# A change to a kernel

A Trainium2 kernel in raw Bass. Each change is traced through the code before it is run; then its result is given, and at the end why.

## The inputs

From the reference program:

~~~python
D_MODEL = 1024
BATCH = 1
SEQ = 512
DEPTH = 1
CHUNK = 64
EPS = 1e-6
NEG_BIG = -1e30
HG_HEADS = 8
HG_DK = 128
HG_DV = 128
HG_QK = HG_HEADS * HG_DK
HG_W = HG_HEADS * HG_DV
ML_HEADS = 4
ML_DQK = 128
ML_DV = 256
ML_CONV = 4
ML_QK = ML_HEADS * ML_DQK
ML_W = ML_HEADS * ML_DV
MB_HEADS = 16
MB_P = 64
MB_GROUPS = 4
MB_N = 128
MB_CONV = 4
MB_W = MB_HEADS * MB_P
MB_CONV_DIM = MB_W + 2 * MB_GROUPS * MB_N
D_FF = 2816
FFN_CONV = 3
N_BRANCH = 3
IN_SPLITS = (HG_QK, HG_QK, HG_W, HG_W,
             2 * ML_QK, ML_W, 2 * ML_HEADS, ML_W,
             MB_W, MB_CONV_DIM, MB_HEADS,
             N_BRANCH * D_MODEL)
N_IN = sum(IN_SPLITS)
MIX_WIDTH = D_MODEL
CONV_WIDTH = MIX_WIDTH // 2
ATTN_HEADS = 8
HEAD_DIM = (MIX_WIDTH - CONV_WIDTH) // ATTN_HEADS
ATTN_WIDTH = ATTN_HEADS * HEAD_DIM
CONV_K = 3
DILATED_CONFIGS = ((128, 1), (512, 4), (2048, 16))
Q_BLOCK = 128
NUM_BUCKETS = 32
MAX_DISTANCE = 1024
NEG = -1e30
_drawn_inputs = setup_inputs
def setup_inputs(seed=0):
    out = dict(first_inputs(seed))
    for name, value in second_inputs(seed + 1).items():
        if name != "x":
            out[name + "_2"] = value
    return out
def setup_inputs(seed=0):
    import zlib
    import numpy as np
    out = dict(_drawn_inputs(seed))
    spreads = {}
    factors = {'hg_norm_g': 3.139,
     'ml_conv_b': 8.0,
     'ml_norm_g': 3.362,
     'mb_conv_b': 3.597,
     'ffn_conv_b': 3.73,
     'conv_b_2': 8.0,
     'q_norm_w_2': 8.0,
     'k_norm_w_2': 8.0,
     'rel_bias_2': 2.771}
    for name, (base, spread) in spreads.items():
        noise = np.random.default_rng([zlib.crc32(name.encode()), seed]).standard_normal(out[name].shape)
        drawn = base * np.exp(spread * noise) if base else spread * noise
        out[name] = jnp.asarray(drawn.astype(out[name].dtype))
    for name, factor in factors.items():
        out[name] = (out[name] * factor).astype(out[name].dtype)
    return out
~~~

## The kernel

This version passes the check below. Parts that the changes do not touch are left out, as marked.

~~~python
from contextlib import ExitStack
import numpy as np
import concourse.bass as bass
from concourse import mybir
P = 128
T = 512
NB = T // P
D = 1024
KT = D // P
F32 = mybir.dt.float32
F32R = mybir.dt.float32r
U32 = mybir.dt.uint32
# ... lines 13 to 18 left out
D_FF = 2816
NF = D_FF // P
# ... lines 21 to 36 left out
J_DN = J_UP + 2 * NF
# ... lines 38 to 76 left out
def build(nc, slabs, x, par_d, const_d, onehot_d, bias_scratch, out):
    with ExitStack() as ctx:
        start = -(-nc.sbuf_base // 64) * 64
        def arena(at):
            pos = [at]
            def take(name, shape, dt=F32):
                n = 4
                for s in shape[1:]:
                    n *= s
                pos[0] = -(-pos[0] // 64) * 64
                t = nc.alloc_sbuf_tensor_at(name, shape, dt, offset=pos[0])
                pos[0] += n
                assert pos[0] <= nc.sbuf_usable_end, (name, pos[0])
                return t
            return take, pos
        sb, sb_pos = arena(start)
        raw_at = -(-sb_pos[0] // 64) * 64
        raw = sb("raw", [P, 4, KT, P])
        wl = arena(raw_at)[0]("wl", [P, 4, KT, P], F32R)
        wh = sb("wh", [P, 4, KT, P], F32R)
        xT = sb("xT", [P, KT, T])
        con_at = -(-sb_pos[0] // 64) * 64
        con = sb("con", [P, K_SELI + 4 * T])
        par = sb("par", [P, N_PAR])
        zero = sb("zero", [P, 1])
        tick = sb("tick", [P, 1])
        gg = sb("gg", [P, KT])
        lbc = sb("lbc", [P, 8])
        lbm = sb("lbm", [P, 8])
        lbt = sb("lbt", [P, 3, 8])
        sb_pos[0] = -(-sb_pos[0] // 64) * 64
        y_at = sb_pos[0]
        yh = sb("yh", [P, KT, T], F32R)
        yl = sb("yl", [P, KT, T], F32R)
        h_at = sb_pos[0]
        hh = sb("hh", [P, KT, T], F32R)
        hl = sb("hl", [P, KT, T], F32R)
        area = sb_pos[0]
        mx, mx_pos = arena(area)
        mixed = mx("mixed", [P, KT, T])
        unit_at = mx_pos[0]
        unit = [mx(f"unit{i}", [P, 6, T]) for i in range(2)]
        gbuf = arena(unit_at)[0]("gbuf", [P, KT, T])
        csh = mx("csh", [P, T], F32R)
        cs = mx("cs", [P, T], F32R)
        selr = mx("selr", [P, P], F32R)
        acol = mx("acol", [P, NB, ML_HEADS])
        dtc = mx("dtc", [P, NB, MB_HEADS])
        ncc = mx("ncc", [P, NB, MB_HEADS])
        totb = mx("totb", [P, NB, MB_HEADS])
        dend = mx("dend", [P, 6, MB_HEADS])
        scratch = mx_pos[0]
        psum = [ctx.enter_context(nc.psum_tensor(f"bank{i}", [P, T], F32)) for i in range(8)]
# ... lines 130 to 136 stand in the diff
            hg_s hg_o hg_sq hg_ss hg_rs hg_y hg_hi hg_lo
            ml_silu ml_tanh ml_nm ml_tr ml_v ml_dx ml_ex ml_qk ml_pt ml_num ml_nm2 ml_ps ml_em ml_h ml_dn ml_sq ml_sa ml_ss
            ml_rs ml_y ml_hi ml_lo
            mb_silu mb_tr mb_xd mb_cb mb_nm mb_dx mb_ex mb_pt mb_ym mb_y mb_sq mb_sa mb_ss mb_rs mb_hi mb_lo
            g_tanh g_acc o_hi o_lo up_c up_s1 up_s2 up_sg up_a up_hi up_lo
            cv_z cv_c cv_y cv_hi cv_lo
            at_silu at_sq at_ss at_tr at_rs at_v at_n at_nh at_nl at_s at_l at_mx at_ex at_sum at_p at_pt at_o at_y
            at_hi at_lo out_sum out_ev0 out_ev1 out_dma""".split()
        S = {n: ctx.enter_context(nc.semaphore(n)) for n in names}
        slab_in = [ctx.enter_context(nc.semaphore(f"slab_in{i}")) for i in range(4)]
        acc_free = [S["acc_free0"], S["acc_free1"]]
        def cc(k, n=P):
            return con[:, k:k + n]
        ident, ones, clampm = cc(K_ID), cc(K_ONES), cc(K_CLAMP)
        def pc(name, i=0):
            if isinstance(i, int):
                return par[:, PAR[name] + i:PAR[name] + i + 1]
            return par[:, bass.ds(i + PAR[name], 1)]
        def tile_of(buf, f):
            if isinstance(f, int):
                return buf[:, f, :]
            return buf[:, bass.ds(f, 1), :].rearrange("p a t -> p (a t)")
        def turned(ap):
            return ap.rearrange("p (b t) -> p b t", b=NB)[:, :, ::-1]
        def even_odd(ap):
            v = ap.rearrange("p (a b t) -> p a b t", b=2, t=P)
            return v[:, :, 0, :], v[:, :, 1, ::-1]
        def slots(ap):
            return [ap[:, k * 2 * P:(k + 1) * 2 * P].rearrange("p (a t) -> p a t", t=P) for k in range(2)]
        def dims(t, first, *steps):
            return bass.AP(tensor=t, offset=first, ap=[list(t[:, :].ap[0])] + [list(s) for s in steps if s[1] > 1])
        def lefts(t, h):
            return dims(t, 0, (2 * P + h, 2), (2 * h, P // h), (1, h))
        def rights(t, h):
            return dims(t, h, (2 * P - h, 2), (2 * h, P // h), (1, h))
        def decay(h, left):
            n = P // h
            t, at = (f1, 0) if h == 1 else (ft, F_AT[h])
            return dims(t, at + (not left), (2 * n + 1 if left else 2 * n - 1, 2), (2, n), (0, h))
        def blk(ap, b, n=1):
            return ap[:, b * P:(b + n) * P]
        def stage(at=scratch):
            return arena(at)[0]
        pr = stage()
        xs = pr("xs", [P, NB, D])
        xn = pr("xn", [P, NB, D])
        xq = pr("xq", [P, D])
        x_ss = pr("x_ss", [P, NB, 2])
        sb_end = scratch + 18 * 4 * T + 64
        nr_at = h_at + NF * 4 * T
        nr, nr_pos = arena(nr_at)
        sqn = [nr(f"sqn{i}", [P, T]) for i in range(2)]
        rsn_at = nr_pos[0]
        rsn = nr("rsn", [P, T])
        htn = [nr(f"htn{i}", [P, T]) for i in range(2)]
        ro = stage(y_at)
        oneh = ro("oneh", [P, W_LINE])
        wrow = ro("wrow", [AT_HEADS, W_LINE])
        onr = arena(-(-sb_end // 64) * 64)[0]("onr", [P, P], F32R)
        hg = stage()
        e0, e1, f1, ft, kk, k1, q1 = (hg(f"hg{i}", [P, T]) for i in range(7))
        at2 = [hg(f"hga{i}", [P, T]) for i in range(2)]
        zq = [hg(f"hgq{i}", [P, T]) for i in range(4)]
        zk = [hg(f"hgk{i}", [P, T // 2]) for i in range(3)]
        dp = hg("hgp", [P, 3 * P * 2])
        dph = hg("hgph", [P, 3 * P * 2], F32R)
        dpl = arena(scratch + 13 * 4 * T + 3 * 2 * T)[0]("hgpl", [P, 3 * P * 2], F32R)
        F_AT = {2 * h: T - T // h for h in (1, 2, 4, 8, 16, 32, 64)}
        SLOT = (0, 2, 1, 3)
        LEVELS = (0, 0, 0, 0, 1, 3, 4)
        MERGED = (0, 0, 0, 1, 4, 5, 6)
        hm = stage(area)
        sqh, rsh, yth, vt = (hm(f"hgm{i}", [P, T]) for i in range(4))
        sql, sqr = (arena(area + i * 4 * T)[0](f"hgs{i}", [P, T], F32R) for i in range(2))
        kt_ = hm("hgkt", [P, 3 * P])
        st_ = hm("hgst", [P, 3 * P])
        ml = stage()
        m_e = ml("m_e", [P, 1280])
        m_p = ml("m_p", [P, 1280])
        m_ps = ml("m_ps", [P, T])
        m_v = ml("m_v", [P, NB, 2 * P])
        m_em, m_dn, m_rd, m_rs = (ml(f"m_{i}", [P, T]) for i in range(4))
        m_h = ml("m_h", [P, 2, T])
        m_sq = ml("m_sq", [P, 2, T])
        mb = stage()
        s_e = mb("s_e", [P, 1280])
        s_p = [mb(f"s_p{i}", [P, 1280]) for i in range(2)]
        s_x = mb("s_x", [P, NB, 4, 64])
        s_y = mb("s_y", [P, 2, T])
        s_sq = mb("s_sq", [P, 2, T])
        s_rs = mb("s_rs", [P, T])
        gs = stage()
        tg = [gs(f"tg{i}", [P, T]) for i in range(2)]
        tm = gs("tm", [P, T])
        rz, r1, r2, r3, r4, r5, ra = (gs(f"row{i}", [P, T]) for i in range(7))
        cum = gs("cum", [P, T])
        rdg = gs("rdg", [P, NB, MB_HEADS])
        rac = gs("rac", [P, 1])
        nr_end = nr_pos[0]
# ... lines 236 to 246 stand in the diff
        cv = stage(con_at + 4 * K_SELI)
        c_u, c_b, c_y, c_z = (cv(f"c_{i}", [P, T]) for i in range(4))
        a_l = [sec(f"a_l{i}", [P, T]) for i in range(4)]
        a_qh = sec("a_qh", [P, T], F32R)
        an = stage(area)
        a_rs = an("a_rs", [P, 2, T])
        a_pt = [an(f"a_pt{i}", [P, T]) for i in range(2)]
        a_sq = an("a_sq", [P, 2, T])
        a_kh = sec("a_kh", [P, T], F32R)
        late = stage(rsn_at)
        a_ql = late("a_ql", [P, T], F32R)
        a_kl = late("a_kl", [P, T], F32R)
        a_v = sec("a_v", [P, NB, P])
        a_st = sec("a_st", [P, 8, 3])
        rr, a_y = sqn
        os_ = [[t[:, :] for t in a_l], [au[0][:, b, :] for b in range(NB)]]
        OFF = {0: (512, 384), 2: (896, 128), 1: (1024, 256)}
        block = ctx.enter_context(nc.Block())
        def filled(eng, j0, it=None, k=0):
            eng.wait_ge(acc_free[j0 % 2], lin(j0 // 2 + 1, it, k // 2))
        @block.sync
        def _(sp):
            def load(slot, j, use):
                wait(sp, S["slab_used"], use)
                src = slabs[bass.ds(j, 1)] if not isinstance(j, int) else slabs[j:j + 1]
                sp.dma_start(raw[:, slot:slot + 1].rearrange("p a k f -> p a (k f)"),
                             src.rearrange("a p n -> p a n")).then_inc(slab_in[slot], 16)
            for b in range(NB):
                sp.dma_start(xs[:, b, :], x.rearrange("a (b p) d -> p (a b) d", p=P)[:, b, :]
                             ).then_inc(S[f"x_in{b}"], 16)
            for j in range(4):
                load(j, j, 0)
# ... lines 279 to 290 left out
        def _(pool):
# ... lines 292 to 295 left out
            def slab_lo(i):
                pool.tensor_tensor(slab(wl, i), slab(raw, i), slab(wh, i).bitcast(F32), ALU.subtract
# ... lines 298 to 300 left out
                pool.tensor_tensor(slab(wh, j), slab(raw, j), zero[:, 0:1].broadcast_to([P, KT * P]), ALU.add
                                   ).then_inc(S["pre_hi"], 1)
                pool.wait_ge(S["pre_hi"], j + 1)
                slab_lo(j)
            with pool.Fori(1, N_SLABS // 4) as it:
                for i in range(4):
                    pool.wait_ge(S["slab_hi"], it * 4 + (i - 3))
                    slab_lo(i)
            for j in range(N_SLABS // 4 * 4, N_SLABS):
                pool.wait_ge(S["slab_hi"], j - 3)
                slab_lo(j % 4)
        @block.tensor
        def _(pe):
            mm = pe.matmul
            def project(j0, it=None, k=0, src=(hh, hl), n=KT, base=0, t0=None, first=True, last=True,
                        ready=(), order=()):
                t0 = j0 if t0 is None else t0
                bank, s = acc[t0 % 2], j0 % 4
                pe.wait_ge(S["slab_split"], lin(j0 + 1, it, k))
                if first:
                    wait(pe, acc_free[t0 % 2], lin(t0 // 2, it, k // 2))
                order = order or range(n)
                for i, b in enumerate(order):
                    if ready:
                        pe.wait_ge(*ready[i])
                    xh, xl = src[0][:, base + b, :], src[1][:, base + b, :]
                    mm(bank[:, :], wh[:, s, b, :], xh, start=first and i == 0, stop=False)
                    mm(bank[:, :], wh[:, s, b, :], xl, start=False, stop=False)
                    ins = mm(bank[:, :], wl[:, s, b, :], xh, start=False, stop=last and i == len(order) - 1)
                if len(order) == n or last:
                    ins.then_inc(S["slab_used"], 1)
            def on_all(bank, c, sem):
                w = selr[:, c:c + 1].broadcast_to([P, P])
# ... lines 334 to 345 stand in the diff
                for g in range(2):
                    k = 2 * b + g
                    wait(pe, S["pro_x"], k - 5)
                    for f in range(4):
                        ins = pe.transpose(blk(psum[2 + k % 6], f), xs[:, b, (4 * g + f) * P:(4 * g + f + 1) * P],
                                           ident)
                    ins.then_inc(S["pro_raw"], 1)
            def turn_in(f):
                if f < 4:
                    pe.wait_ge(S["pro_x"], f + 3)
                elif f < 6:
                    pe.wait_ge(S["pro_xa"], f - 3)
                else:
                    pe.wait_ge(S["nrm_lo"], f - 5)
                for b in range(NB):
                    pe.wait_ge(S["pro_n"], b + 1)
                    ins = pe.transpose(blk(psum[2 + (8 + f) % 6], b), xn[:, b, f * P:(f + 1) * P], ident)
                ins.then_inc(S["pro_tr"], 1)
            for f in range(6):
                turn_in(f)
            for f in range(KT):
                project(J_HG, order=(f,), first=f == 0, last=f == KT - 1, ready=[(S["nrm_lo"], f + 1)])
                if f < 2:
                    turn_in(6 + f)
            for i in range(1, 4):
                project(J_HG + i)
            pe.wait_ge(S["params_in"], 16)
            pe.wait_ge(S["masks_in"], 16)
            pe.wait_ge(S["onr_set"], 1)
            pe.wait_ge(S["onehot_in"], 16)
            for c, bank in ((0, b7), (1, b5)):
                mm(bank[0:AT_HEADS, :], par[:, PAR["rel"]:PAR["rel"] + AT_HEADS], oneh[:, c * T:(c + 1) * T],
                   start=True, stop=True).then_inc(S["wb_mm"], 1)
            def sum_all(bank, h, l, sem):
                mm(bank[:, :], onr[:, :], h, start=True, stop=False)
                mm(bank[:, :], onr[:, :], l, start=False, stop=True).then_inc(sem, 1)
            def row_sums():
# ... lines 383 to 385 left out
                for b in range(NB):
                    pe.transpose(blk(b6, b), blk(cum, b), ident)
                for b in range(NB):
                    ins = pe.transpose(blk(b7, b), blk(r5, b), ident)
                ins.then_inc(S["row_mm"], 1)
            def row_ends():
                pe.wait_ge(S["row_done"], 4)
                mm(b5[:, 0:NB * MB_HEADS], ones, rdg[:, :, :].rearrange("p b h -> p (b h)"),
# ... lines 394 to 409 left out
            def hg_half(s, u, p, j0, it):
                U = unit[p]
                before = not isinstance(u, int) or u > 0
                if s == 2:
# ... lines 414 to 417 left out
                    mm(b5[:, :], onr[:, :], dph[:, 0:T], start=True, stop=False)
                    mm(b5[:, :], onr[:, :], dpl[:, 0:T], start=False, stop=True)
                    mm(b4[:, 0:2 * P], onr[:, :], dph[:, T:T + 2 * P], start=True, stop=False)
                    mm(b4[:, 0:2 * P], onr[:, :], dpl[:, T:T + 2 * P], start=False, stop=True
# ... lines 422 to 447 left out
            def hg_out(u, p):
# ... lines 449 to 453 left out
                for b in range(NB):
                    k = SLOT[b]
                    ins = mm(blk(b6, k), blk(vt, k), blk(at2[p], k), start=True, stop=b == 0)
                    if b:
                        ins = mm(blk(b6, k), blk(st_, b - 1), blk(q1, k), start=False, stop=True)
                ins.then_inc(S["hg_o"], 1)
            def hg_sum(u):
# ... lines 461 to 463 left out
                sum_all(b7, sqr[:, :], sql[:, :], S["hg_ss"])
            def ml_part(part, u):
                p = u % 2
                U, j = unit[p], ml_slab(u)
                if part == 0:
# ... lines 469 to 476 left out
                    for v in range(2):
                        filled(pe, j + 2 + v)
                        for b in range(NB):
                            ins = pe.transpose(blk((b6, b7)[v], b), blk(U[:, 2 + v, :], b), ident)
# ... lines 481 to 492 left out
                elif part == 2:
# ... lines 494 to 497 left out
                    for bank, w in ((b6, lambda b: m_v[:, b, 0:P]), (b7, lambda b: m_v[:, b, P:2 * P])):
# ... lines 499 to 505 left out
                    mm(b5[:, :], ones, m_ps[:, :], start=True, stop=True).then_inc(S["ml_num"], 1)
                    on_all(b2, ROW_F + u, S["ml_nm2"])
            def ml_finish(u):
                pe.wait_ge(S["ml_sa"], u + 1)
                mm(b3[:, :], ones, m_sq[:, 0, :], start=True, stop=True).then_inc(S["ml_ss"], 1)
# ... lines 511 to 518 left out
            def mb_values(g, h):
# ... lines 520 to 522 left out
                bank = (b6, b7)[h // 2]
# ... lines 524 to 531 left out
            def mb_start(g):
# ... lines 533 to 539 left out
                for i in range(2):
                    for b in range(2):
                        for v in range(2):
                            ins = pe.transpose(blk((b6, b7)[i], 2 * b + v), blk(U[:, 2 + v, :], 2 * i + b), ident)
# ... lines 544 to 552 left out
            def mb_finish(g):
# ... lines 554 to 556 left out
                mm(b5[:, :], ones, s_sq[:, 0, :], start=True, stop=True).then_inc(S["mb_ss"], 1)
# ... lines 558 to 637 left out
            project(J_UP, src=(yh, yl), ready=[(S["nrm_lo"], KT + 1 + b) for b in range(KT)])
# ... lines 639 to 641 left out
            with pe.Fori(1, NF // 2) as it:
# ... lines 643 to 649 left out
            for i in range(4):
                if i == 1:
                    late_sums(2)
                project(J_AT + i, src=(yh, yl), t0=J_AT - DN_SHIFT + i,
                        ready=[(S["nrm_lo"], 2 * KT + 1 + b) for b in range(KT)] if i == 0 else ())
            def head_rows(hd):
                return slice(64 * hd, 64 * hd + 64)
            def at_scores(q, t):
                wait(pe, S["at_l"], 8 * t + 2 * q)
                for k, (a, b) in enumerate(((a_qh, a_kh), (a_qh, a_kl), (a_ql, a_kh))):
                    for hd in range(2):
                        r = head_rows(hd)
                        ins = mm((b5, b6)[hd][:, :], a[r, q * P:(q + 1) * P], b[r, :], start=k == 0, stop=k == 2)
# ... lines 663 to 671 left out
            def at_values(q, t):
# ... lines 673 to 676 left out
                for b in range(NB):
                    for hd in range(2):
                        r = head_rows(hd)
                        ins = mm(b7[r, q * P:(q + 1) * P], a_v[:, b, r], blk(a_pt[hd], b),
# ... lines 681 to 683 left out
            def at_sums(t):
                for i in range(2):
                    pe.wait_ge(S["at_sq"], 2 * t + i + 1)
                    wait(pe, S["at_l"], 8 * t)
                    mm((b5, b6)[i][:, :], cc(K_BD), a_sq[:, i, :], start=True, stop=True).then_inc(S["at_ss"], 1)
# ... lines 689 to 732 left out
            out_banks = ((acc[1], acc[0], b4, b5), (b6, b2, b3, b7))
            def out_free(g, b):
                if b == 0 and g == 0:
                    pe.wait_ge(S["x2_done"], 9)
# ... lines 737 to 755 left out
        def _(act):
# ... lines 757 to 761 left out
            def slab_hi(j, it=None, k=0):
                i = j % 4
                act.wait_ge(slab_in[i], lin(16 * (j // 4 + 1), it, 4 * k))
                A(wh[:, i].rearrange("p k f -> p (k f)"), raw[:, i].rearrange("p k f -> p (k f)"), ACT.Copy
                  ).then_inc(S["slab_hi"], 1)
            act.dma_start(con[:, 0:K_BD], const_d[:, 0:K_BD]).then_inc(S["ident_in"], 16)
            act.dma_start(par[:, :], par_d).then_inc(S["params_in"], 16)
            exp_tables()
            def norm_in():
                for b in range(NB):
                    ss, rs = x_ss[:, b, 0:1], x_ss[:, b, 1:2]
                    act.wait_ge(S[f"x_in{b}"], 16)
                    wait(act, S["pro_sq"], b)
                    A(xq[:, :], xs[:, b, :], ACT.Square, accum_out=ss).then_inc(S["pro_sq"], 1)
                    act.wait_ge(S["pro_sq"], b + 1)
                    A(rs, ss, ACT.Ln, scale=1.0 / D, bias=EPS).then_inc(S["pro_rs"], 1)
                    act.wait_ge(S["pro_rs"], 2 * b + 1)
                    A(rs, rs, ACT.Exp, scale=-0.5).then_inc(S["pro_rs"], 1)
                for g in range(2):
                    act.wait_ge(S["pro_raw"], 7 + g)
                    A(xT[:, 4 * g:4 * g + 4, 3 * P:], psum[2 + g][:, :].rearrange("p (f t) -> p f t", f=4), ACT.Copy
                      ).then_inc(S["pro_xa"], 1)
                act.wait_ge(S["params_in"], 16)
                for f in range(KT):
                    act.wait_ge(S["pro_tr"], f + 1)
                    A(hh[:, f, :], psum[2 + (8 + f) % 6][:, :], ACT.Identity, scale=pc("norm1", f)
                      ).then_inc(S["nrm_hi"], 1)
                    if f == 3:
                        act.dma_start(con[:, K_BD:N_CONST], const_d[:, K_BD:]).then_inc(S["masks_in"], 16)
                        act.dma_start(oneh[:, :], onehot_d).then_inc(S["onehot_in"], 16)
            def late_squares(m):
                for f in range(KT):
                    if m == 2:
                        for c in range(3):
                            slab_hi(J_DN + 3 * f + c + 3)
                    act.wait_ge(S["nrm_h"], 8 * (m - 1) + f + 1)
# ... lines 798 to 809 stand in the diff
                act.wait_ge(S["nrm_rs"], 2 * m - 1)
                A(rsn[:, :], rsn[:, :], ACT.Exp, scale=-0.5).then_inc(S["nrm_rs"], 1)
            norm_in()
            act.wait_ge(S["lb_step"], 1)
            A(lbt[:, 1, :], lbt[:, 0, :], ACT.Exp).then_inc(S["lb_step"], 1)
            def bias_out():
                for c, bank in ((0, b7), (1, b5)):
                    act.wait_ge(S["wb_mm"], c + 1)
                    A(wrow[:, c * T:(c + 1) * T], bank[0:AT_HEADS, :], ACT.Copy).then_inc(S["wb_ev"], 1)
                act.wait_ge(S["wb_ev"], 2)
                act.dma_start(bias_scratch, wrow[:, :]).then_inc(S["wb_out"], 16)
            def copy_out(j0, dst, it=None, k=0, bank=None):
                act.wait_ge(S["slab_used"], lin(j0 + 1, it, k))
                A(dst, acc[j0 % 2][:, :], ACT.Copy).then_inc(acc_free[j0 % 2], 1)
            def copy_turned(j0, dst, it=None, k=0):
                act.wait_ge(S["slab_used"], lin(j0 + 1, it, k))
                (a, b), (c, d) = even_odd(acc[j0 % 2][:, :]), slots(dst)
                A(c, a, ACT.Copy)
                A(d, b, ACT.Copy).then_inc(acc_free[j0 % 2], 1)
            def hg_keep(j, u):
                h = 1 << j
                act.wait_ge(S["hg_z"], u * 16 + (2 + 2 * j))
                wait(act, S["hg_c"], u * 14 + 2 * j)
                wait(act, S["hg_lv"], u * 7 + LEVELS[j])
                if j:
                    A(dims(zk[j % 3], 0, (h, 2), (2 * h, P // h), (1, h)), lefts(k1, h), ACT.Copy
                      ).then_inc(S["hg_c"], 1)
                if j == 3:
                    act.wait_ge(S["hg_pd"], u * 2 + 2)
                if j == 6:
                    wait(act, S["hg_o"], u * 1)
                A(lefts(zq[(j + 1) % 4] if j < 6 else q1, h), lefts(zq[j % 4], h), ACT.Copy).then_inc(S["hg_c"], 1)
                if j == 0:
                    wait(act, S["hg_tr"], u * 2)
                    A(rights(k1, h), rights(kk, h), ACT.Copy).then_inc(S["hg_c"], 1)
# ... lines 845 to 860 left out
            def hg_square(u):
# ... lines 862 to 864 left out
                A(sqr[:, :], b6[:, :], ACT.Square).then_inc(S["hg_sq"], 1)
                A(sqh[:, :], b6[:, :], ACT.Square).then_inc(S["hg_sq"], 1)
            def hg_round(u):
                act.wait_ge(S["hg_pd"], u * 2 + 2)
                wait(act, S["hg_lv"], u * 7 - 5)
                A(dph[:, :], dp[:, :], ACT.Copy).then_inc(S["hg_ph"], 1)
            def hg_rms(u):
                act.wait_ge(S["hg_ss"], u + 1)
                wait(act, S["hg_y"], u * 3)
                A(rsh[:, :], b7[:, :], ACT.Ln, scale=1.0 / P, bias=EPS).then_inc(S["hg_rs"], 1)
                act.wait_ge(S["hg_rs"], u * 2 + 1)
                A(rsh[:, :], rsh[:, :], ACT.Exp, scale=-0.5).then_inc(S["hg_rs"], 1)
            def hg_hi(u):
                act.wait_ge(S["hg_y"], u * 3 + 3)
                A(tile_of(yh, u), yth[:, :], ACT.Copy).then_inc(S["hg_hi"], 1)
            def hg_part(part, u, U, j0, nxt, it):
# ... lines 881 to 895 left out
                elif part == 2:
# ... lines 897 to 903 left out
                    A(vt[:, :], b4[:, :], ACT.Copy).then_inc(S["hg_v"], 1)
# ... lines 905 to 907 left out
                else:
# ... lines 909 to 916 left out
                    A(kt_[:, :], b5[:, 0:3 * P], ACT.Copy).then_inc(S["hg_kt"], 1)
# ... lines 918 to 927 left out
            def ml_part(part, u):
                p = u % 2
                U, j = unit[p], ml_slab(u)
                if part == 0:
# ... lines 932 to 951 left out
                    for v in range(2):
                        act.wait_ge(S["ml_tr"], 2 * u + v + 1)
                        wait(act, S["ml_num"], 3 * u)
                        A(m_v[:, :, v * P:(v + 1) * P], (b6, b7)[v][:, :].rearrange("p (b d) -> p b d", b=NB),
                          ACT.Copy).then_inc(S["ml_v"], 1)
# ... lines 957 to 972 left out
            def ml_hi(u):
                for v in range(2):
# ... lines 975 to 977 left out
                    A(yh[:, 2 * u + v, :], m_h[:, v, :], ACT.Copy, scale=0.5).then_inc(S["ml_hi"], 1)
# ... lines 979 to 1004 left out
            def mb_hi(g):
                for v in range(2):
# ... lines 1007 to 1009 left out
                    A(yh[:, 2 * g + v, :], s_y[:, v, :], ACT.Copy).then_inc(S["mb_hi"], 1)
# ... lines 1011 to 1049 left out
            for f in range(KT):
# ... lines 1051 to 1055 left out
                if f == 6:
                    act.wait_ge(S["row_mm"], 1)
                    A(ra[:, :], b4[:, :], ACT.Copy).then_inc(S["row_ev"], 1)
# ... lines 1059 to 1122 left out
            for f in range(KT):
                act.wait_ge(S["g_acc"], KT + f + 1)
                A(hh[:, f, :], mixed[:, f, :], ACT.Copy, scale=0.5).then_inc(S["o_hi"], 1)
# ... lines 1126 to 1130 left out
            def up_scale(v, p, it):
                filled(act, J_UP + 2 * p + v, it, 4)
                A((f_g, f_v)[v][p][:, :], f_t[v][:, :], ACT.Identity,
                  scale=pc("fcw", lin(3 * NF * v + 3 * p + 2, it, 6)), bias=pc("fcb", lin(p + NF * v, it, 2))
                  ).then_inc(S["up_c"], 1)
                slab_hi(J_UP + 2 * p + v + 3, it, 4)
            def up_hi(p, it):
                act.wait_ge(S["up_a"], lin(p + 1, it, 2))
                A(tile_of(fh, lin(p, it, 2)), f_s[p % 2][:, :], ACT.Copy).then_inc(S["up_hi"], 1)
# ... lines 1140 to 1148 left out
            with act.Fori(1, NF // 2) as it:
                up_pair(it)
            up_hi(NF - 1, None)
# ... lines 1152 to 1158 left out
            act.wait_ge(S["lt_step"], 2)
            A(sqn[0][:, :], sqn[1][:, :], ACT.Ln, scale=1.0 / D, bias=EPS).then_inc(S["nrm_rs"], 1)
            act.wait_ge(S["nrm_rs"], 5)
            A(sqn[0][:, :], sqn[0][:, :], ACT.Exp, scale=-0.5).then_inc(S["nrm_rs"], 1)
# ... lines 1163 to 1170 left out
            def at_copy(n):
                act.wait_ge(S["at_tr"], n + 1)
                wait(act, S["at_o"], n - 1)
                A(a_pt[n % 2][:, :], (b2, b3)[n % 2][:, :], ACT.Copy).then_inc(S["at_pt"], 1)
            def at_hi(t):
                act.wait_ge(S["at_y"], t + 1)
                A(hh[:, 4 + t, :], a_y[:, :], ACT.Copy).then_inc(S["at_hi"], 1)
# ... lines 1178 to 1180 left out
            def cv_hi(t):
                act.wait_ge(S["cv_y"], 5 * t + 5)
                A(hh[:, t, :], c_y[:, :], ACT.Copy).then_inc(S["cv_hi"], 1)
            at_squares(0)
            slab_hi(J_AT + 6)
            for n in range(2 * AT_HEADS):
# ... lines 1187 to 1194 left out
                if part == 0:
                    for i in range(2):
                        act.wait_ge(S["at_ss"], 3 * t + i + 1)
                        wait(act, S["at_n"], 2 * t)
                        A(a_rs[:, i, :], (b5, b6)[i][:, :], ACT.Ln, scale=1.0 / AT_DH, bias=EPS
# ... lines 1200 to 1205 left out
                if part == 0:
                    act.wait_ge(S["at_ss"], 3 * t + 3)
                    wait(act, S["at_o"], 8 * t)
                    A(a_v[:, :, :].rearrange("p b d -> p (b d)"), b4[:, :], ACT.Copy).then_inc(S["at_v"], 1)
# ... lines 1210 to 1216 left out
                      accum_out=a_st[:, i, 1:2]).then_inc(S["at_ex"], 1)
                if t < 3:
                    slab_hi(nxt + 4)
                if part == 3:
                    silu_tables()
                    if t < 3:
                        at_squares(t + 1)
            cv_silu(3)
            at_copy(30)
            at_copy(31)
            slab_hi(J_O2 + 3)
            cv_hi(3)
            at_hi(3)
            for i in range(4, 7):
                slab_hi(J_O2 + i)
            for g in range(2):
                for b in (0, 2):
                    act.wait_ge(S["out_sum"], 3 * g + b + 1)
                    A(os_[g][b], (acc[1], None, b4, None, b6, None, b3)[4 * g + b][:, :], ACT.Copy
                      ).then_inc(S["out_ev0"], 1)
                    if g == 0 and b == 0:
                        slab_hi(J_O2 + 7)
        @block.vector
        def _(dve):
            TT, TS, STT = dve.tensor_tensor, dve.tensor_scalar, dve.scalar_tensor_tensor
            for b in range(NB):
                for g in range(2):
                    if b < 3:
                        dve.wait_ge(S["pro_raw"], 2 * b + g + 1)
                        dve.tensor_copy(xT[:, 4 * g:4 * g + 4, b * P:(b + 1) * P],
                                        psum[2 + 2 * b + g][:, :].rearrange("p (f t) -> p f t", f=4)
                                        ).then_inc(S["pro_x"], 1)
# ... lines 1249 to 1256 stand in the diff
            for f in range(KT):
                dve.wait_ge(S["nrm_hi"], f + 1)
# ... lines 1259 to 1264 stand in the diff
            dve.wait_ge(S["lb_step"], 2)
            dve.reciprocal(lbt[:, 2, :], lbt[:, 1, :]).then_inc(S["lb_step"], 1)
            dve.wait_ge(S["lb_step"], 3)
            TT(lbt[:, 0, :], lbt[:, 1, :], lbt[:, 2, :], ALU.mult).then_inc(S["lb_step"], 1)
            dve.wait_ge(S["lb_step"], 4)
            TT(lbc[:, :], lbt[:, 0, :], lbt[:, 0, :], ALU.subtract).then_inc(S["lb_step"], 1)
            dve.wait_ge(S["lb_step"], 5)
            TS(lbm[:, :], lbc[:, :], -1.0, 1.0, ALU.mult, ALU.add).then_inc(S["lb_step"], 1)
            dve.wait_ge(S["lb_step"], 6)
            step = [0]
            def row(ins):
                step[0] += 1
                ins.then_inc(S["row_step"], 1)
                dve.wait_ge(S["row_step"], step[0])
            def clamp_f(j0, dst, it=None):
                dve.wait_ge(S["slab_used"], lin(j0 + 1, it, 8))
                (a, b), (c, d) = even_odd(acc[j0 % 2][:, :]), slots(dst)
                TS(c, a, -40.0, None, ALU.max)
                TS(d, b, -40.0, None, ALU.max).then_inc(acc_free[j0 % 2], 1)
            def hg_forget(u):
                dve.wait_ge(S["hg_f"], u + 1)
                wait(dve, S["hg_z"], u * 16 - 12)
                wait(dve, S["hg_t"], u * 7 - 6)
                c = slice(u, u + 1) if isinstance(u, int) else bass.ds(u, 1)
                TS(f1[:, :], e0[:, :], lbm[:, c], lbc[:, c], ALU.mult, ALU.add).then_inc(S["hg_k"], 1)
            def hg_first(u, U):
                dve.wait_ge(S["hg_k"], u + 1)
                wait(dve, S["hg_lv"], u * 7 - 2)
                wait(dve, S["hg_c"], u * 14 - 4)
                wait(dve, S["hg_z"], u * 16)
                wait(dve, S["hg_pd"], u * 2)
                TS(kk[:, :], f1[:, :], -1.0, 1.0, ALU.mult, ALU.add).then_inc(S["hg_z"], 1)
                dve.wait_ge(S["hg_silu"], u * 2 + 1)
                TT(zq[0][:, :], U[:, HG_Q, :], f1[:, :], ALU.mult).then_inc(S["hg_z"], 1)
            for i in range(2):
                dve.tensor_copy(at2[i][:, :], zero[:, 0:1].broadcast_to([P, T])).then_inc(S["lb_step"], 1)
            dve.wait_ge(S["lb_step"], 8)
# ... lines 1302 to 1318 left out
            def rows_part(f):
# ... lines 1320 to 1346 left out
                elif f == 6:
# ... lines 1348 to 1355 left out
                    STT(cs[:, :], csh[:, :].bitcast(F32), cc(K_AGAIN, 1), r3[:, :], ALU.mult, ALU.subtract
                        ).then_inc(S["rnm_done"], 1)
                elif f == 7:
                    dve.wait_ge(S["row_mm"], 2)
                    TS(ncc[:, :, :], cols(b6, MB_HEADS), -1.0, None, ALU.mult).then_inc(S["row_done"], 1)
                    dve.tensor_copy(dtc[:, :, :], cols(b7, MB_HEADS)).then_inc(S["row_done"], 1)
# ... lines 1362 to 1419 left out
            def hg_rest(u):
                dve.wait_ge(S["hg_ph"], u + 1)
                dve.wait_ge(S["hg_pd"], u * 2 + 2)
                TT(dpl[:, :], dp[:, :], dph[:, :].bitcast(F32), ALU.subtract).then_inc(S["hg_pl"], 1)
            def hg_sum_rest(u):
                dve.wait_ge(S["hg_sq"], u * 2 + 2)
                TT(sql[:, :], sqh[:, :], sqr[:, :].bitcast(F32), ALU.subtract).then_inc(S["hg_sl"], 1)
# ... lines 1427 to 1457 left out
            def hg_y(u, U):
# ... lines 1459 to 1461 left out
                (a, b), (c, d), (e, f) = slots(b6[:, :]), slots(rsh[:, :]), even_odd(yth[:, :])
# ... lines 1463 to 1467 left out
            def hg_lo(u):
                dve.wait_ge(S["hg_hi"], u + 1)
                dve.wait_ge(S["hg_y"], u * 3 + 3)
                TT(tile_of(yl, u), yth[:, :], tile_of(yh, u).bitcast(F32), ALU.subtract).then_inc(S["hg_lo"], 1)
# ... lines 1472 to 1545 left out
            def ml_part(part, u):
# ... lines 1547 to 1568 left out
                elif part == 2:
# ... lines 1570 to 1581 left out
                    for v in range(2):
                        TT(m_h[:, v, :], (b6, b7)[v][:, :], m_rd[:, :], ALU.mult).then_inc(S["ml_h"], 1)
# ... lines 1584 to 1586 left out
            def ml_end(u):
# ... lines 1588 to 1597 left out
                for v in range(2):
                    dve.wait_ge(S["ml_hi"], 2 * u + v + 1)
                    dve.wait_ge(S["ml_y"], 4 * u + 4)
                    STT(yl[:, 2 * u + v, :], m_h[:, v, :], 0.5, yh[:, 2 * u + v, :].bitcast(F32),
                        ALU.mult, ALU.subtract).then_inc(S["ml_lo"], 1)
# ... lines 1603 to 1617 left out
            def mb_xdt(g):
                wait(dve, S["mb_ym"], 4 * g)
                for i in range(2):
                    dve.wait_ge(S["mb_tr"], 2 * g + i + 1)
                    TT(s_x[:, 2 * i:2 * i + 2], (b6, b7)[i][:, :].rearrange("p (b h d) -> p b h d", b=2, h=4),
                       dtc[:, 2 * i:2 * i + 2, 4 * g:4 * g + 4].unsqueeze(3).broadcast_to([P, 2, 4, 64]), ALU.mult
                       ).then_inc(S["mb_xd"], 1)
            def mb_y(g):
# ... lines 1626 to 1630 left out
                for v in range(2):
                    STT(s_y[:, v, :], U[:, 2 + v, :], pc("mbd", 2 * g + v), (b6, b7)[v][:, :],
# ... lines 1633 to 1642 left out
            def mb_lo(g):
                for v in range(2):
                    dve.wait_ge(S["mb_hi"], 2 * g + v + 1)
                    dve.wait_ge(S["mb_y"], 6 * g + 4 + v + 1)
                    TT(yl[:, 2 * g + v, :], s_y[:, v, :], yh[:, 2 * g + v, :].bitcast(F32), ALU.subtract
# ... lines 1648 to 1675 left out
                mb_y(g)
                mb_norm(g)
            mb_lo(MB_GROUPS - 1)
            with dve.Fori(0, KT // 4) as it:
                for f in range(4):
                    t = J_G2 + KT + f
                    fo = it * 4 + f
                    dve.wait_ge(S["slab_used"], it * 4 + (t + 1))
                    dve.wait_ge(S["g_tanh"], it * 4 + (f + 1))
                    dve.wait_ge(S["g_acc"], it * 4 + (f + KT))
                    STT(tm[:, :], tile_of(gbuf, fo), 1.0, acc[t % 2][:, :], ALU.add, ALU.mult
                        ).then_inc(acc_free[t % 2], 1)
                    filled(dve, t, it, 4)
                    TT(tile_of(mixed, fo), tile_of(mixed, fo), tm[:, :], ALU.add).then_inc(S["g_acc"], 1)
                    dve.wait_ge(S["o_hi"], it * 4 + (f + 1))
                    STT(tile_of(hl, fo), tile_of(mixed, fo), 0.5, tile_of(hh, fo).bitcast(F32),
                        ALU.mult, ALU.subtract).then_inc(S["o_lo"], 1)
            def add_residual(j0, used, m):
                for f in range(KT):
                    t = j0 + f
                    dve.wait_ge(S["slab_used"], used(f))
                    TT(xT[:, f, :], xT[:, f, :], acc[t % 2][:, :], ALU.add).then_inc(acc_free[t % 2], 1)
                    filled(dve, t)
                    if f >= 2:
                        dve.wait_ge(S["nrm_hi"], 8 * m + f - 1)
                        dve.wait_ge(S["nrm_lo"], 8 * m + f - 1)
                    TS(htn[f % 2][:, :], xT[:, f, :], pc("norm2", f) if m == 1 else gg[:, f:f + 1], None, ALU.mult
                       ).then_inc(S["nrm_h"], 1)
                    for q in range(m):
                        if f >= 2:
                            add_squares(m, f - 1, q)
                    dve.wait_ge(S["nrm_h"], 8 * (m - 1) + f + 1)
# ... lines 1708 to 1717 stand in the diff
            dve.wait_ge(S["nrm_rs"], 2)
            def up_leave(v, p, it):
                j0 = J_UP + 2 * p + v
                dve.wait_ge(S["slab_used"], lin(j0 + 1, it, 4))
                wait(dve, S["up_s2"], lin(2 * p + v - 1, it, 4))
                TT(f_t[v][:, :], acc[j0 % 2][:, :], rsn[:, :], ALU.mult).then_inc(acc_free[j0 % 2], 1)
            def up_conv(v, p, it):
                w0 = lin(3 * NF * v + 3 * p, it, 6)
                d, n = (f_g, f_v)[v][p % 2], lin(2 * p + v + 1, it, 4)
                filled(dve, J_UP + 2 * p + v, it, 4)
                dve.wait_ge(S["up_c"], n)
                STT(d[:, 1:], f_t[v][:, 0:T - 1], pc("fcw", w0 + 1), d[:, 1:], ALU.mult, ALU.add
                    ).then_inc(S["up_s1"], 1)
                dve.wait_ge(S["up_s1"], n)
                STT(d[:, 2:], f_t[v][:, 0:T - 2], pc("fcw", w0), d[:, 2:], ALU.mult, ALU.add
                    ).then_inc(S["up_s2"], 1)
            def up_join(p, it):
                dve.wait_ge(S["up_sg"], lin(p + 1, it, 2))
                dve.wait_ge(S["up_s2"], lin(2 * p + 2, it, 4))
                s = f_s[p % 2][:, :]
                TT(s, s, f_v[p % 2][:, :], ALU.mult).then_inc(S["up_a"], 1)
            def up_low(p, it):
                dve.wait_ge(S["up_hi"], lin(p + 1, it, 2))
                j = lin(p, it, 2)
                TT(tile_of(fl, j), f_s[p % 2][:, :], tile_of(fh, j).bitcast(F32), ALU.subtract
                   ).then_inc(S["up_lo"], 1)
            def up_pair(it):
                for p in range(2):
                    more = p or it is not None
                    up_leave(0, p, it)
                    if more:
                        up_conv(1, p - 1, it)
# ... lines 1750 to 1755 left out
            with dve.Fori(1, NF // 2) as it:
                up_pair(it)
            up_conv(1, NF - 1, None)
            up_join(NF - 1, None)
            up_low(NF - 1, None)
            add_residual(J_DN, lambda f: J_DN + 3 * f + 3, 2)
            dve.wait_ge(S["nrm_rs"], 4)
            dve.wait_ge(S["lt_ss"], 3)
            TT(sqn[1][:, :], rsn[:, :], rsn[:, :], ALU.mult).then_inc(S["lt_step"], 1)
            dve.wait_ge(S["lt_step"], 1)
            TT(sqn[1][:, :], sqn[1][:, :], b7[:, :], ALU.mult).then_inc(S["lt_step"], 1)
            dve.wait_ge(S["nrm_rs"], 6)
            TT(sqn[0][:, :], sqn[0][:, :], rsn[:, :], ALU.mult).then_inc(S["lt_step"], 1)
            dve.wait_ge(S["lt_step"], 3)
# ... lines 1770 to 1774 left out
            for f in range(KT):
                STT(xT[:, f, :], xT[:, f, :], pc("final", f), rsn[:, :], ALU.mult, ALU.mult).then_inc(S["x2_done"], 1)
            dve.wait_ge(S["wb_in"], 16)
            def at_norms(t):
# ... lines 1779 to 1789 left out
                TT(a_ql[:, :].rearrange("p (b t) -> p b t", b=NB), turned(q),
                   a_qh[:, :].bitcast(F32).rearrange("p (b t) -> p b t", b=NB), ALU.subtract).then_inc(S["at_nl"], 1)
                dve.wait_ge(S["at_nh"], 2 * t + 2)
                TT(a_kl[:, :], k, a_kh[:, :].bitcast(F32), ALU.subtract).then_inc(S["at_nl"], 1)
            def at_logits(i, t):
# ... lines 1795 to 1798 left out
                STT(a_l[i % 4][:, :], (b5, b6)[i % 2][:, :], AT_DH ** -0.5,
# ... lines 1800 to 1809 left out
            def at_end(t):
# ... lines 1811 to 1815 left out
                TT(a_y[:, :].rearrange("p (b t) -> p b t", b=NB), turned(b7[:, :]), U, ALU.mult).then_inc(S["at_y"], 1)
            def at_lo(t):
                dve.wait_ge(S["at_hi"], t + 1)
                dve.wait_ge(S["at_y"], t + 1)
                TT(hl[:, 4 + t, :], a_y[:, :], hh[:, 4 + t, :].bitcast(F32), ALU.subtract).then_inc(S["at_lo"], 1)
# ... lines 1821 to 1845 left out
            def cv_lo(t):
                dve.wait_ge(S["cv_hi"], t + 1)
                dve.wait_ge(S["cv_y"], 5 * t + 5)
                TT(hl[:, t, :], c_y[:, :], hh[:, t, :].bitcast(F32), ALU.subtract).then_inc(S["cv_lo"], 1)
# ... lines 1850 to 1877 left out
            for g in range(2):
                for b in (1, 3):
# ... lines 1880 to 1883 left out
                    dve.tensor_copy(os_[g][b], (None, acc[0], None, b5, None, b2, None, b7)[4 * g + b][:, :]
# ... lines 1885 to 1923 left out
def slabs_of(i):
# ... lines 1925 to 1956 left out
    for j in range(NF):
# ... lines 1958 to 2013 left out
~~~

## The check

Each version is built for the chip and then run in the instruction-level simulator with its race detector on. The run must end, and the outputs must be finite and agree with the reference within bounds. A version can fail by a data race, a semaphore race, a deadlock, NaN or inf, wrong values, a read of memory that it has not written, or a refusal by the build. The simulator fills memory that was never written with NaN and refuses most reads of bytes that still belong to an earlier tile.

## Change 1, to the kernel above

~~~diff
--- before.py
+++ after.py
@@ -130,7 +130,7 @@
         acc = psum[:2]
         b2, b3, b4, b5, b6, b7 = psum[2:]
         names = """params_in ident_in onr_set masks_in x_in0 x_in1 x_in2 x_in3 onehot_in pre_hi slab_hi slab_split slab_used acc_free0 acc_free1 zero_set
-            pro_raw pro_x pro_xa pro_sq pro_rs pro_n pro_tr nrm_rs nrm_h nrm_hi nrm_lo lt_sq lt_add lt_ss lt_step x2_done lb_step
+            pro_raw pro_x pro_xa pro_sq pro_rs pro_n pro_tr nrm_rs nrm_h nrm_hi nrm_lo lt_sq lt_add lt_hi lt_lo lt_ss lt_step x2_done lb_step
             wb_mm wb_ev wb_out wb_in row_step row_act row_mm row_ev row_a row_done rnm_done
             conv_step
             hg_silu hg_e hg_l hg_f hg_k hg_t hg_c hg_tr hg_v hg_kt hg_lv hg_z hg_pd hg_ph hg_pl hg_sl hg_at hg_stp
@@ -236,11 +236,15 @@
         fl = stage(h_at)("fl", [P, NF, T], F32R)
         ff = stage(nr_end)
         fh = ff("fh", [P, NF, T], F32R)
+        def ff_at(k, name):
+            return arena(nr_end + (NF + k) * 4 * T)[0](name, [P, T], F32R)
         f_g = [ff(f"f_g{i}", [P, T]) for i in range(2)]
         f_v = [ff(f"f_v{i}", [P, T]) for i in range(2)]
         f_s = [ff(f"f_s{i}", [P, T]) for i in range(2)]
         f_t = [ff(f"f_t{i}", [P, T]) for i in range(2)]
         lt_sum, lt_new = f_g, (f_v, f_s)
+        lt_l = [ff_at(2 * i, f"lt_l{i}") for i in range(2)]
+        lt_h = [ff_at(2 * i, f"lt_h{i}") for i in (1, 2)]
         sec = stage(nr_end)
         wb = sec("wb", [P, AT_HEADS, W_BIAS])
         au = [sec(f"au{i}", [P, 4, T]) for i in range(2)]
@@ -334,12 +338,9 @@
                 mm(bank[:, :], w, cs[:, :], start=True, stop=True).then_inc(sem, 1)
             def late_sums(m):
                 for q in range(m):
-                    pe.wait_ge(S["lt_add"], 6 * (m - 1) + 5 * m + q + 1)
-                    mm((b6, b7)[q][:, :], ones, lt_sum[q][:, :], start=True, stop=False)
-                for q in range(m):
-                    pe.wait_ge(S["lt_sq"], 8 * (m - 1) + 7 * m + q + 1)
-                    mm((b6, b7)[q][:, :], ones, lt_new[q][1][:, :], start=False, stop=True
-                       ).then_inc(S["lt_ss"], 1)
+                    pe.wait_ge(S["lt_hi"], m + q)
+                    pe.wait_ge(S["lt_lo"], m + q)
+                    sum_all((b6, b7)[q], lt_h[q][:, :], lt_l[q][:, :], S["lt_ss"])
             pe.wait_ge(S["ident_in"], 16)
             for b in range(NB):
                 pe.wait_ge(S[f"x_in{b}"], 16)
@@ -798,12 +799,15 @@
                     A(yh[:, f, :], htn[f % 2][:, :], ACT.Copy).then_inc(S["nrm_hi"], 1)
                     for q in range(m):
                         if f >= 3:
-                            act.wait_ge(S["lt_add"], 6 * (m - 1) + (f - 3) * m + q + 1)
+                            act.wait_ge(S["lt_add"], 7 * (m - 1) + (f - 3) * m + q + 1)
                         dst = lt_new[q][f % 2] if f else lt_sum[q]
                         A(dst[:, :], xT[:, f, :], ACT.Square, scale=pc("final", f) if q else 1.0
                           ).then_inc(S["lt_sq"], 1)
                     if m == 1:
                         slab_hi(J_O + f + 3)
+                for q in range(m):
+                    act.wait_ge(S["lt_add"], 7 * (m - 1) + 6 * m + q + 1)
+                    A(lt_h[q][:, :], lt_sum[q][:, :], ACT.Copy).then_inc(S["lt_hi"], 1)
             def late_rms(m):
                 act.wait_ge(S["lt_ss"], m)
                 A(rsn[:, :], b6[:, :], ACT.Ln, scale=1.0 / D, bias=EPS).then_inc(S["nrm_rs"], 1)
@@ -1249,8 +1253,6 @@
                 dve.wait_ge(S["pro_rs"], 2 * b + 2)
                 TS(xn[:, b, :], xs[:, b, :], x_ss[:, b, 1:2], None, ALU.mult).then_inc(S["pro_n"], 1)
             dve.wait_ge(S["zero_set"], 1)
-            dve.wait_ge(S["ident_in"], 16)
-            dve.tensor_copy(onr[:, :], ones).then_inc(S["onr_set"], 1)
             dve.wait_ge(S["params_in"], 16)
             lg = par[:, PAR["lb"]:PAR["lb"] + 8]
             TT(lbt[:, 0, :], lg, lg, ALU.subtract).then_inc(S["lb_step"], 1)
@@ -1259,6 +1261,8 @@
                 STT(hl[:, f, :], psum[2 + (8 + f) % 6][:, :], pc("norm1", f), hh[:, f, :].bitcast(F32),
                     ALU.mult, ALU.subtract).then_inc(S["nrm_lo"], 1)
             dve.wait_ge(S["pro_xa"], 2)
+            dve.wait_ge(S["ident_in"], 16)
+            dve.tensor_copy(onr[:, :], ones).then_inc(S["onr_set"], 1)
             dve.wait_ge(S["masks_in"], 16)
             TT(gg[:, :], par[:, PAR["final"]:PAR["final"] + KT], par[:, PAR["normw2"]:PAR["normw2"] + KT], ALU.mult
                ).then_inc(S["x2_done"], 1)
@@ -1708,10 +1712,17 @@
                     dve.wait_ge(S["nrm_hi"], 8 * m + f + 1)
                     TT(yl[:, f, :], htn[f % 2][:, :], yh[:, f, :].bitcast(F32), ALU.subtract
                        ).then_inc(S["nrm_lo"], 1)
+                for q in range(m):
+                    add_squares(m, KT - 1, q)
+                for q in range(m):
+                    dve.wait_ge(S["lt_add"], 7 * (m - 1) + 6 * m + q + 1)
+                    dve.wait_ge(S["lt_hi"], m + q)
+                    TT(lt_l[q][:, :], lt_sum[q][:, :], lt_h[q][:, :].bitcast(F32), ALU.subtract
+                       ).then_inc(S["lt_lo"], 1)
             def add_squares(m, f, q):
                 dve.wait_ge(S["lt_sq"], 8 * (m - 1) + f * m + q + 1)
                 if f > 1:
-                    dve.wait_ge(S["lt_add"], 6 * (m - 1) + (f - 2) * m + q + 1)
+                    dve.wait_ge(S["lt_add"], 7 * (m - 1) + (f - 2) * m + q + 1)
                 TT(lt_sum[q][:, :], lt_sum[q][:, :], lt_new[q][f % 2][:, :], ALU.add
                    ).then_inc(S["lt_add"], 1)
             add_residual(J_O, lambda f: J_O + f + 1, 1)
~~~

### Trace

1. The diff, in order.
 - `names`: adds semaphores `lt_hi` and `lt_lo`.
 - Layout: adds `ff_at`, `lt_l` (F32R, k = 0, 2) and `lt_h` (F32R, k = 2, 4) over the `f_g/f_v/f_s` area.
 - PE `late_sums`: the two fp32 products per q become `sum_all` over `lt_h[q]`, `lt_l[q]` with `onr`, into b6/b7.
 - ACT `late_squares`: the `lt_add` base goes from 6 to 7 per earlier m; a rounding copy into `lt_h[q]` is added, raising `lt_hi`.
 - DVE prologue: the `onr` copy and its `ident_in` wait move after the norm loop and after `pro_xa`.
 - DVE `add_residual`: adds `add_squares(m, KT - 1, q)` and a subtraction into `lt_l[q]`, raising `lt_lo`. `add_squares`: base 6 becomes 7.

2. Counts of `lt_add`. Inside the loop, `add_squares(m, f - 1, q)` runs for f = 2..7, so squares 1..6 are added: 6 per q. The new call adds square 7: 7 per q. After m=1 the value is 7; after m=2 it is 7 + 14 = 21. For m=2, the add of square f and row q brings it to 7 + 2(f-1) + q + 1. The chain wait at f=7 is 7 + 10 + q + 1 = 18 + q, exactly the add of square 6 for that q. For m=1, f=7 waits for 6. The first chained one, m=2, f=2, waits for 8 + q, its own square-1 add. These agree.

3. Counts on ACT. Square f reuses `lt_new[q][f % 2]`, last read by the add of square f-2, whose count is 7(m-1) + (f-3)m + q + 1, the value waited for. The middle trip m=2, f=5, q=1 waits for 7+4+2 = 13, and the add of square 3 gives 7+4+1+1 = 13. The copy waits for 7(m-1)+6m+q+1: 7 for m=1, then 20 and 21. Each covers the final add into `lt_sum[q]`. `lt_sq` is 8 after m=1; the last add for m=2 waits for 8+14+q+1 = 23, 24, also the total of 24. No deadlock comes from these counts.

4. `lt_hi` and `lt_lo`. ACT alone raises `lt_hi`: 1 in m=1, then 2 and 3. DVE alone raises `lt_lo` the same way. The waits are `m + q`: 1; then 2, 3. Each wait names one increment, so there is no semaphore race. PE's `lt_ss` goes 1, then 2, 3, which fits `act.wait_ge(S["lt_ss"], m)` and the DVE's wait for 3.

5. Is the moved `onr` copy still before its use? PE waits for `onr_set` ≥ 1 after the four HG projections. Those need `nrm_lo`, raised by DVE before the copy, and `pro_xa` reaches 2 from ACT on `pro_raw` 7 and 8, produced early by PE. `ident_in` is a DMA raised independently. No cycle forms, and the printed first `onr` use is later than the wait.

6. Operand legality. `sum_all` uses F32R `onr`, F32R `lt_h` and F32R `lt_l`, as it does with `sqr` and `sql`. The copies and the subtraction write SBUF. Start True then False with stop on the second gives one accumulation group per bank, and b6 and b7 are separate banks.

7. Addresses of the new tensors. `ff` starts at `nr_end`; `fh` takes NF units of 2048 bytes (NF = 22). In units after it: f_g0 = 0, f_g1 = 1, f_v0 = 2, f_v1 = 3, f_s0 = 4, f_s1 = 5, f_t0 = 6, f_t1 = 7. `lt_l` uses `ff_at(2 * i)` for i = 0, 1: units 0 and 2. `lt_h` uses i = 1, 2: units 2 and 4. So `lt_l[0]` is `lt_sum[0]`, `lt_h[0]` is f_v0, `lt_h[1]` is f_s0, and `lt_l[1]` is f_v0 too.

8. Is `lt_l[0]` over `lt_sum[0]` safe? The subtraction is in place with identical addresses element by element, and ACT's read of `lt_sum[0]` is finished by the `lt_hi` wait. Is `lt_h[0]` over `lt_new[0][0]` safe? That buffer last held square 6, read by an add covered by the copy's wait. For `lt_h[1]`, f_s0 is `lt_new[1][0]`, also covered. These close.

9. Is `lt_l[1]` over `lt_h[0]` safe in m=2? DVE q=0 reads `lt_h[0]` and raises `lt_lo` to 2. DVE q=1 then waits for `lt_add` 21 and `lt_hi` 3 and writes `lt_l[1]`, unit 2. PE q=0 waits for `lt_hi` 2 and `lt_lo` 2 and reads `lt_h[0]`, unit 2, in the first matmul of `sum_all`. The DVE write waits on nothing from PE: `lt_ss` 2 is not in its waits. The PE read does not wait for `lt_lo` 3 until it has issued q=0. Read and write of the same 2048 bytes per partition are unordered. In m=1 only q=0 exists, so there is no conflict there.

10. Could an earlier chain order them anyway? PE reaches `late_sums(2)` after `project(J_AT)`, whose last `ready` wait is `nrm_lo` 24. DVE raises that before the last adds and both subtractions, so it does not cover the q=1 write. A later order would not help either: if DVE writes first, PE multiplies the low part of row 1 in place of the high part of row 0, and b6 is badly wrong.

11. Is `onr` intact at the late sums? Offsets from `h_at`: area 32768; `mixed` 16384, units 24576, csh and cs 4096, selr 512, acol 64, three of 256, dend 384, giving scratch at 79552. `sb_end` = 79552 + 36864 + 64 = 116480, the start of `onr`, 512 bytes long. `nr_end` = 45056 + 10240 = 55296; `fh` ends at 100352; f_t1 spans 114688 to 116736. It overlaps the first 256 bytes of `onr`. `up_leave` with v=1 writes `f_t[1]`, so the late sum of m=2 reads 64 damaged columns of `onr` unless some omitted line rewrites it. For m=1 the sum is safe: `dve.wait_ge(S["nrm_rs"], 2)` stands before `up_leave`, and late_rms follows `lt_ss`.

12. Does step 11 come before step 9? Both touch the first matmul of `late_sums(2)`. The `onr` damage is ordered by semaphores and would show as wrong values at the output. The conflict on unit 2 is unordered on every schedule and is what a race detector reports during the run. Forecast: a data race between the DVE write of `lt_l[1]` and the PE read of `lt_h[0]`, with wrong values behind it.

Verdict before the run: it fails with a data race (chance of passing: 3 in 100).

### Result

The version read memory that it had not written, or went out of bounds.

~~~text
RuntimeError: Attempt to read data for sbuf tensor onr_88 (id: 45) accessed memory that's potentially conflicting with
  - f_t1_155 (line 87, 
~~~

## Trying a fix

Step 11 found it: `onr_88` is the ones tensor read by `late_sums(2)`, and `f_t1_155` is the later tensor on its first 256 bytes; the message is cut after "line 87,". A repair must rewrite `onr` after the last `f_t[1]` use. Step 9's clash needs mending too.

~~~diff
--- before.py
+++ after.py
@@ -244,5 +244,5 @@
         f_t = [ff(f"f_t{i}", [P, T]) for i in range(2)]
         lt_sum, lt_new = f_g, (f_v, f_s)
-        lt_l = [ff_at(2 * i, f"lt_l{i}") for i in range(2)]
+        lt_l = [ff_at(i, f"lt_l{i}") for i in range(2)]
         lt_h = [ff_at(2 * i, f"lt_h{i}") for i in (1, 2)]
         sec = stage(nr_end)
@@ -338,4 +338,5 @@
                 mm(bank[:, :], w, cs[:, :], start=True, stop=True).then_inc(sem, 1)
             def late_sums(m):
+                pe.wait_ge(S["onr_set"], m)
                 for q in range(m):
                     pe.wait_ge(S["lt_hi"], m + q)
@@ -1770,4 +1771,5 @@
             up_join(NF - 1, None)
             up_low(NF - 1, None)
+            dve.tensor_copy(onr[:, :], ones).then_inc(S["onr_set"], 1)
             add_residual(J_DN, lambda f: J_DN + 3 * f + 3, 2)
             dve.wait_ge(S["nrm_rs"], 4)
~~~

The last `up_conv` and `up_join` waits order the new `onr` copy after the ACT and DVE reads of `f_t[1]`, and PE waits for count 2. Count 2 follows the first late sum through `nrm_rs`. `lt_l[1]` moves to unit 1, in place over `lt_sum[1]`, whose ACT read `lt_hi` 3 covers. No space is added. The remaining risk is an omitted line that uses `onr_set` or these bytes, which is small. Chance of passing: 88 in 100.

The patched version passed the check.

The run confirms that both faults are gone in the simulator; the patched version was not run on a chip. The patch cures them: `onr` is rebuilt after the last use of `f_t[1]`, and `lt_l[1]` lies on `lt_sum[1]`. It keeps the whole change, at the price of a second copy and one more `wait_ge` line on `onr_set`, which runs in both late sums. The try said that a repair must rewrite `onr`; that is too strict. An address for `onr` that no tile written before the late sums overlaps would also remove the first fault, but the printed lines do not show whether there is room for one. No run tested the `lt_l` hunk or the `onr` hunks alone, so neither is proven separately.

## Why change 1 failed

The rule is the check's: the simulator refuses most reads of bytes that another tile now holds, and this one is among them. Before the change, `late_sums` multiplied by `ones`, and the printed uses of `onr` came before `up_leave` wrote over its bytes, so the overlap did no harm.

The second fault falls under another rule of the check: a read and a write of the same bytes on two engines need an order between them. The old products read only `lt_sum` and `lt_new`, and nothing wrote a low part.

By the code a chip would be harmed as well (not run): FFN values would stand in for ones in the stationary operand, and half the output partitions of the sums would be wrong.

The trace in hindsight. Step 12 went wrong. Step 11 had the exact overlap, but step 12 said it "would show as wrong values at the output", without applying the stated rule that the simulator refuses most reads of bytes now held by another tile. The overwrite by `up_leave` is ordered before `late_sums(2)`, so on any schedule `onr` holds another tile's bytes at that read. The race was ranked above it with no ground for its being met first.

Step 9's finding stands in the code, but the first run stopped on `onr` and did not show it. The counts in steps 2 to 4 and the bytes in step 11 recount correctly.

To carry over. When a change extends the use of an old constant tile to a later phase, add up in bytes every arena tile written in between. If an ordered overwrite precedes the new read, and the read is among those that the simulator refuses (most are), forecast the simulator's refusal of another tile's bytes rather than wrong values.
